# A change to a kernel

A Trainium2 kernel in raw Bass. Each change is traced through the code before it is run; then its result is given, and at the end why.

## The inputs

From the reference program:

~~~python
D_MODEL = 1024
BATCH = 1
SEQ = 256
DEPTH = 2
DEC_BATCH = 8
DEC_SEQ = 8
PAST_LEN = 2048
PAGE_SIZE = 128
HEAD_DIM = 64
N_HEADS = 8
N_KV_HEADS = 2
GROUP = N_HEADS // N_KV_HEADS
ATTN_DIM = N_HEADS * HEAD_DIM
KV_DIM = N_KV_HEADS * HEAD_DIM
WINDOW = 128
ATTN_SCALE = HEAD_DIM ** -0.5
CONV_DIM = 256
CONV_WIDTH = 3
N_MEM = 256
MEM_HEADS = 4
MEM_DIM = MEM_HEADS * HEAD_DIM
N_BRANCH = 3
IN_DIM = ATTN_DIM + 2 * KV_DIM + 3 * CONV_DIM + MEM_DIM + N_BRANCH * D_MODEL
D_FF = 2816
N_EXPERTS = 8
TOP_K = 2
N_DENSE = (DEPTH + 1) // 2
N_MOE = DEPTH // 2
ALPHA = (2 * DEPTH) ** 0.25
BETA = (8 * DEPTH) ** -0.25
LN_EPS = 1e-5
kernel_name = "hybrid_swa_sink_shortconv_memxattn_moe_deepnorm_step"
~~~

The reference program's inputs, by name, type and shape:

~~~text
x_prompt: float32 [1, 256, 1024]
x_sample: float32 [8, 8, 1024]
mem_prompt: float32 [1, 256, 1024]
cache_win_k: float32 [2, 8, 128, 2, 64]
cache_win_v: float32 [2, 8, 128, 2, 64]
cache_conv: float32 [2, 8, 2, 256]
cache_mem_k: float32 [2, 8, 256, 4, 64]
cache_mem_v: float32 [2, 8, 256, 4, 64]
w_in: float32 [2, 1024, 4864]
conv_w: float32 [2, 3, 256]
sink: float32 [2, 8]
p_attn: float32 [2, 512, 1024]
p_conv: float32 [2, 256, 1024]
p_mem: float32 [2, 256, 1024]
w_o: float32 [2, 1024, 1024]
w_mem_k: float32 [2, 1024, 256]
w_mem_v: float32 [2, 1024, 256]
ln1_g: float32 [2, 1024]
ln1_b: float32 [2, 1024]
ln2_g: float32 [2, 1024]
ln2_b: float32 [2, 1024]
ffn_w_gate: float32 [1, 1024, 2816]
ffn_w_up: float32 [1, 1024, 2816]
ffn_w_down: float32 [1, 2816, 1024]
router_w: float32 [1, 1024, 8]
router_b: float32 [1, 8]
exp_w_gate: float32 [1, 8, 1024, 2816]
exp_w_up: float32 [1, 8, 1024, 2816]
exp_w_down: float32 [1, 8, 2816, 1024]
~~~

## The kernel

This version passes the check below. Parts that the changes do not touch are left out, as marked.

~~~python
from contextlib import ExitStack
import concourse.bass as bass
from concourse import mybir
F32 = mybir.dt.float32
F32R = mybir.dt.float32r
BF16 = mybir.dt.bfloat16
I32 = mybir.dt.int32
U32 = mybir.dt.uint32
ALU = mybir.AluOpType
ACT = mybir.ActivationFunctionType
AX = mybir.AxisListType.X
P = 128
D = 1024
KD = D // P
NP = 256
NB = 8
TS = 8
NS = NB * TS
T = NP + NS
HD = 64
NEG = -1.0e30
SCALE = HD ** -0.5
ALPHA = 4 ** 0.25
EPS = 1e-5
FF = 2816
NBLK = FF // 256
KF = FF // P
DOWN_K = ((0, 8), (8, 16), (16, KF))
# ... lines 29 to 40 left out
TILES = ((0, 128), (128, 128), (256, 64))
# ... lines 42 to 59 left out
        at, width = HIDDEN[h]
# ... lines 61 to 111 left out
    after = {0: [], 1: [("event", "memk", 0, 0)], 3: []}
# ... lines 113 to 124 left out
        after[w].sort(key=lambda x: 3 if x[0] == "event" and x[1] != "probs" else order[x[0]])
# ... lines 126 to 153 left out
def build_trunk(nc, A, O):
    with ExitStack() as ctx:
# ... lines 156 to 171 left out
        def sem(name):
            return ctx.enter_context(nc.semaphore(name))
# ... lines 174 to 180 left out
        ident = take("ident", [P, P])
        mean_of_at = place["at"]
        mean_of = take("mean_of", [P, P])
# ... lines 184 to 189 left out
        small = take("small", [P, 64])
        eps = take("eps", [P, 1])
        rb = take("rb", [NE, 1])
        std_at = place["at"]
        std = take("std", [P, T])
# ... lines 195 to 211 left out
        qT = take("qT", [P, 4, NP])
        qS = take("qS", [P, NB, 4, TS])
        qmT = take("qmT", [P, 2, NP])
        qm_diag = take("qm_diag", [P, 2, NB, 32])
        kvT = take("kvT", [P, 2, T])
        uext = take("uext", [P, 2, NP + 2 + NB * (TS + 2)])
# ... lines 218 to 236 left out
        xstage = at("xstage", [P, 3, D], F32, mix_at)
        mstage = at("mstage", [P, 2, D], F32, mix_at + 12288)
        mTh = at("mTh", [P, KD, NP], F32R, oah_at)
        mTl = at("mTl", [P, KD, NP], F32R, oah_at + 8192)
        mtok = at("mtok", [P, 2, 2, 256], F32, mix_at + 36864)
        vstage = at("vstage", [76, P], F32, mix_at + 40960)
        hTh = at("hTh", [P, 22, T], F32R, mix_at)
        hTl = at("hTl", [P, 22, T], F32R, mix_at + 4 * 22 * T)
        silu = at("silu", [P, 2, 2, T], F32, mix_at + 8 * 22 * T)
        hfull = at("hfull", [P, 2, 2, T], F32, mix_at + 8 * 22 * T + 16 * T)
# ... lines 247 to 256 stand in the diff
        xtokl = take("xtokl", [P, 2, D], F32R)
        xsam = take("xsam", [P, D], F32R)
        xel = take("xel", [P, KD, 2 * P], F32R)
        acc = take("acc", [P, 3, D])
        heh = take("heh", [P, 14, P], F32R)
# ... lines 262 to 264 left out
        ygh = take("ygh", [P, 2, D], F32R)
        ygl = take("ygl", [P, 2, D], F32R)
# ... lines 267 to 271 left out
        pair = take("pair", [P, 3, 4])
# ... lines 273 to 294 left out
        yraw = [nc.alloc_sbuf_tensor_at(f"yraw{j}", [P, D], F32, offset=ygh_at + 4 * D * j) for j in range(2)]
        place_tmp, place_row, share = top[:, :, 0:2], top[:, :, 2:4], top[:, :, 4:6]
        place_idx, token_idx, rank_e, limit = topi[:, :, 0:2], topi[:, :, 2:4], chosen, cnt[:, 0:1]
        row_at = [rows_at + 4 * D * i for i in range(5)] + [rows_at]
        rows = [nc.alloc_sbuf_tensor_at(f"rows{i}", [P, D], F32, offset=o) for i, o in enumerate(row_at)]
        slots_in = [nc.alloc_sbuf_tensor_at(f"slots_in{j}", [P, D], F32, offset=rows_at + 4 * D * j) for j in range(2)]
        ybuf = nc.dram_tensor("ybuf", (ROUNDS * NE * P, D), F32).ap()
# ... lines 302 to 304 left out
        yout = at("yout", [P, 3, D], F32, scratch_at)
        junk = at("junk", [P, 3, D], F32, scratch_at + 4 * 3 * D)
# ... lines 307 to 311 left out
        zeros = at("zeros", [P, UNIT], F32, mem_kT_at)
        gain = at("gain", [P, D], F32, ring_at + 4 * UNIT)
        shift = at("shift", [P, D], F32, ring_at + 4 * UNIT + 4 * D)
        low_moe = low + [at(f"low{s}", [P, UNIT], F32R, ext_at + 4 * UNIT * (s - RING))
                         for s in range(RING, RING_MOE)]
# ... lines 317 to 324 stand in the diff
        lo_done = sem("lo_done")
        unit_done = sem("unit_done")
        zeroed = sem("zeroed")
        ld_x = [sem(f"ld_x{t}") for t in range(3)]
# ... lines 329 to 369 left out
        first_cp = sem("first_cp")
        shifted = sem("shifted")
        centered_late = sem("centered_late")
        x_full = sem("x_full")
        ahead = sem("ahead")
        summed = sem("summed")
        sq_summed = sem("sq_summed")
        mean_mm = sem("mean_mm")
        mean_cp = sem("mean_cp")
# ... lines 379 to 385 stand in the diff
        rstd_done = sem("rstd_done")
        normed = sem("normed")
        xh_done = sem("xh_done")
        x_new = sem("x_new")
# ... lines 390 to 399 left out
        rt_diff = sem("rt_diff")
        rt_exp = sem("rt_exp")
# ... lines 402 to 448 left out
        START = [(bank, k % 3, 4 * (k // 3)) for k, bank in enumerate((2, 3, 4, 5, 6, 7))]
        START += [(bank, k // 2, 4 * (k % 2)) for k, bank in enumerate((4, 5, 6, 7))]
# ... lines 451 to 483 left out
        def unit_source(u):
# ... lines 485 to 502 left out
            k0, k1 = DOWN_K[i % 3]
# ... lines 504 to 507 left out
        def _(sp):
# ... lines 509 to 533 left out
            def expert_unit(e, m):
                unit = EXPERT[m % NX]
                s = (m + MOE_FIRST) % RING_MOE
                if unit[0] == "d":
                    i = unit[1]
                    src = A["exp_w_down"][0][expert(e), 256 * i:256 * i + 256, :]
                    sp.dma_start(tiled(raw_moe[s], D), src.rearrange("o (k p) n -> p (o k) n", p=P)).then_inc(ld[s], 16)
# ... lines 541 to 583 left out
            for buf, name in ((gain, "ln2_g"), (shift, "ln2_b")):
                sp.dma_start(buf[:, :], A[name][1:2, :].to_broadcast([P, D])).then_inc(ld_gb, 16)
            for t, (t0, tn) in enumerate(TILES):
                sp.wait_ge(fin_cp, t + 1)
                dst = (O["y_prompt"][0, t0:t0 + tn, :] if t < 2
# ... lines 589 to 592 left out
        def _(pool):
            steps = [0]
            def link(ins):
                steps[0] += 1
                ins.then_inc(pchain, 1)
                pool.wait_ge(pchain, steps[0])
            link(pool.memset(ident[:, :], 0.0))
            pool.affine_select(out=ident[:, :], in_=ident[:, :], compare_op=ALU.not_equal, fill=1.0,
                               base=0, pattern=[[-1, P]], channel_multiplier=1).then_inc(const, 1)
            pool.memset(mean_of[:, :], 1.0 / D).then_inc(const, 1)
# ... lines 603 to 607 left out
            pool.memset(eps[:, :], EPS).then_inc(const, 1)
# ... lines 609 to 612 left out
            for i, name in enumerate(("ln1_g", "ln1_b", "ln2_g", "ln2_b")):
# ... lines 614 to 627 left out
            for l in range(2):
                pool.dma_start(sink_p[:, l, :], A["sink"][l:l + 1, :].to_broadcast([P, 8])).then_inc(ld_const, 16)
                for kv in range(2):
                    for b in range(4):
                        pool.dma_start(
                            sink_s[32 * b:32 * b + 32, l, kv:kv + 1],
                            A["sink"][l, 4 * kv:4 * kv + 4].unsqueeze(1).to_broadcast([4, 8]).unsqueeze(2)
                        ).then_inc(ld_const, 16)
            for i, (buf, name) in enumerate(((mtok, "mem_k_prompt"), (mv, "mem_v_prompt"))):
# ... lines 637 to 641 left out
            def sums(L):
                st = stats[L % 2]
                for f in range(1, KD - 2):
                    if f == 1:
                        pool.wait_ge(shifted, 2 * L + 2)
                    else:
                        pool.wait_ge(resid, KD * L + f + 1)
                        pool.wait_ge(summed, 5 * L + f - 1)
                        pool.wait_ge(sq_summed, 5 * L + f - 1)
                    pool.tensor_tensor(st[:, S1, :], x[:, 0, :] if f == 1 else st[:, S1, :], x[:, f, :], ALU.add
                                       ).then_inc(summed, 1)
                    pool.wait_ge(squared, KD * L + f + 1)
                    pool.tensor_tensor(st[:, S2, :], st[:, SQ if f == 1 else S2, :], st[:, SQ + f % 2, :], ALU.add
# ... lines 655 to 661 stand in the diff
                if l == 1:
                    sums(1)
                    centre(1)
                    pool.wait_ge(unit_done, UNIT_OF[("fd", 0, NDOWN - 1)] + 1)
                    pool.memset(qm_diag[:, :, :, :], 0.0).then_inc(zeroed, 1)
# ... lines 667 to 682 left out
                for i, kind in enumerate("kv"):
# ... lines 684 to 720 left out
            link(pool.tensor_tensor(rb[:, :], rb[:, :], rb[:, :], ALU.subtract))
# ... lines 722 to 730 left out
            link(pool.tensor_tensor(rb[:, :], rb[:, :], rb[:, :], ALU.subtract))
            pool.wait_ge(xe_lo, loops * 4 + 12)
            link(pool.tensor_tensor(rb[:, :], rb[:, :], rb[:, :], ALU.subtract))
# ... lines 734 to 744 left out
        def _(act):
            def hi(n):
# ... lines 747 to 752 left out
                act.activation(high[n % HI_RING][:, columns(n)], raw[n % RING][:, columns(n)], ACT.Copy).then_inc(hi_done, 1)
            def hi_moe(step, m):
# ... lines 755 to 757 left out
                act.activation(high[(N_DENSE + m) % HI_RING][:, :], raw_moe[s][:, :], ACT.Copy).then_inc(hi_done, 1)
            def start_part(k):
                act.wait_ge(start_tr, k + 1)
                bank, t, f = START[k]
                t0, tn = TILES[t]
                src = ps[:, bank, :].rearrange("p (f t) -> p f t", t=P)[:, :, 0:tn]
                act.activation((xh if k < X_STARTS else mTh)[:, f:f + 4, t0:t0 + tn], src, ACT.Copy).then_inc(start_hi, 1)
            for h, done in ((0, first_hi), (1, hi_done)):
# ... lines 766 to 768 left out
                act.activation(high[0][:, HALVES[h]], raw[0][:, HALVES[h]], ACT.Copy).then_inc(done, 1)
            hi(1)
            act.wait_ge(const, CONSTS)
            def memory():
                for k in range(X_STARTS, len(START)):
                    start_part(k)
                for n, u in enumerate(MEM_UNITS):
                    hi(UNIT_OF[u] + AHEAD)
                    if n in (1, 2):
                        l = n - 1
                        act.wait_ge(mkT_tr, l + 1)
                        act.activation(mkT[:, l, :, :], ps[:, 4 + l, :].rearrange("p (a m) -> p a m", m=256),
                                       ACT.Copy).then_inc(mkT_cp, 1)
            def event_copy(l, e):
                kind, g, r = e
                act.wait_ge(tr_mm, l * N_EVENTS + EVENT_NO[e] + 1)
                if kind == "memk":
                    act.activation(mem_kT[:, 2 * r:2 * r + 2, :, :],
                                   ps_tr[:, :, :].rearrange("p b (a m) -> p b a m", m=256), ACT.Copy).then_inc(tr_cp, 1)
                elif kind == "kvtok":
# ... lines 789 to 792 left out
                    act.activation(uext[:, :, NP + 2:].rearrange("p f (b t) -> p f b t", t=TS + 2)[:, :, :, 0:2],
                                   ps_tr[:, 0, 384:416].rearrange("p (f b r) -> p f b r", f=2, r=2),
                                   ACT.Copy).then_inc(tr_cp, 1)
                elif kind == "conv":
                    act.activation(uout[:, :], ps_tr[0:18, 0, 0:256], ACT.Copy).then_inc(tr_cp, 1)
                elif kind == "wink":
                    act.activation(win_kT[:, :, :], ps_tr[:, :, :].rearrange("p b (s m) -> p (b s) m", m=P),
                                   ACT.Copy).then_inc(tr_cp, 1)
                else:
# ... lines 802 to 804 left out
                    if jk == "smem":
                        act.activation(pT[:, :, 0:128], ps_tr[:, :, 0:128], ACT.Copy).then_inc(tr_cp, 1)
                    elif jk == "pmem" or (jk == "pwin" and ji[0] == 1):
                        act.activation(pT[:, :, :], ps_tr[:, :, :], ACT.Copy).then_inc(tr_cp, 1)
                    elif jk == "pwin":
                        act.activation(pT[:, 0, :], ps_tr[:, 0, :], ACT.Copy).then_inc(tr_cp, 1)
                    else:
                        act.activation(pT[:, 0, :], ps_tr[:, 0, :], ACT.Copy)
                        act.activation(pT[0:64, 1, :], ps_tr[0:64, 1, :], ACT.Copy).then_inc(tr_cp, 1)
            def exps(l, j):
# ... lines 815 to 823 left out
                for g in range(n):
                    src, scale = (sc, 1.0) if win else (ps_sc, SCALE)
                    last = act.activation(sc[:, g, 0:w], src[:, g, 0:w], ACT.Exp, bias=small[:, 8 + g:9 + g],
                                          scale=scale, accum_out=small[:, 16 + g:17 + g])
                if win:
                    last = act.activation(small[:, 24:28], small[:, 12:16], ACT.Exp)
                last.then_inc(exp_done, 1)
            def by_token(l, j):
                act.wait_ge(pvt_mm, 2 * l + JOBS[j][1] + 1)
                act.activation(otok[:, :], ps[:, 3, 0:256], ACT.Copy).then_inc(pvt_cp, 1)
            def o_copy(l, j):
                act.wait_ge(pv_mm, l * NJ + j + 1)
                for high_part, _, view, src in attention_out(j):
                    last = act.activation(view(high_part), src, ACT.Copy)
                last.then_inc(o_hi, 1)
            def z_copy(l, f):
# ... lines 840 to 842 left out
                if 2 <= f < 6:
                    for a in range(2):
                        head = 2 * (f - 2) + a
                        kv, g = head // 4, head % 4
                        to, of = slice(64 * kv, 64 * kv + 64), slice(64 * a, 64 * a + 64)
                        act.activation(qT[to, g, :], src[of, 0:NP], ACT.Copy)
                        last = act.activation(qS[to, :, g, :], src[of, NP:T].rearrange("p (b t) -> p b t", t=TS), ACT.Copy)
                elif 6 <= f < 8:
                    last = act.activation(kvT[:, f - 6, :], src, ACT.Copy)
                elif 8 <= f < 14:
                    last = act.activation(hbc[:, f - 8, :], src, ACT.Copy)
                elif f < 2:
                    p = f
                    act.wait_ge(zeroed, 2 * l + 2)
                    act.activation(qmT[:, p, :], src[:, 0:NP], ACT.Copy)
                    for a in range(2):
                        h = slice(64 * a, 64 * a + 64)
                        last = act.activation(qm_diag[h, p, :, (2 * p + a) * 8:(2 * p + a) * 8 + 8],
                                              src[h, NP:T].rearrange("p (b t) -> p b t", t=8), ACT.Copy)
                else:
                    g = (f - 14) % 8
                    if f >= 22:
                        act.wait_ge(merge_done, l * len(MERGES)
                                    + MERGE_NO[("pconv" if f < 30 else "pmem", g)] + 1)
                    last = act.activation(gate[:, g, :], src, ACT.Tanh, scale=0.5)
# ... lines 868 to 874 stand in the diff
                else:
                    act.wait_ge(resid, KD * L + f + 1)
                    act.wait_ge(sq_summed, 5 * L + max(f - 2, 1))
                act.activation(stats[L % 2][:, SQ + f % 2, :], x[:, f, :], ACT.Square).then_inc(squared, 1)
            def layer_norm(L, split, vec):
                sq = sq_dense
                if L in (0, 2):
                    act.wait_ge(dma_mid, 16 * (8 + 20 * (L // 2 + 1)))
# ... lines 883 to 892 stand in the diff
                for f in range(KD):
                    act.wait_ge(normed, KD * L + f + 1)
                    g, b = vecs[:, vec + f:vec + f + 1], vecs[:, vec + 16 + f:vec + 17 + f]
                    out, done = (x, x_done) if not split else (xh, xh_done) if f < 2 else (x, x_full)
                    act.activation(out[:, f, :], sq[:, f, :], ACT.Identity, scale=g, bias=b).then_inc(done, 1)
                    if split and f >= 3:
                        rounded(f - 1)
                if split:
                    rounded(KD - 1)
            def mixer(l):
                units = layer_units(l)
                for i, u in enumerate(units):
                    n = UNIT_OF[u]
                    hi(n + AHEAD)
                    if u[0] == "z":
                        z_copy(l, 2 * u[2])
                        z_copy(l, 2 * u[2] + 1)
                        if u[2] == 7:
                            act.wait_ge(conv_done, l + 1)
                            act.activation(och[:, :, :], hbc[:, 4:6, :], ACT.Copy).then_inc(och_done, 1)
# ... lines 913 to 923 left out
                    if u[0] == "pattn":
                        for f in range(4 * u[2], 4 * u[2] + 4):
                            act.wait_ge(merge_done, l * len(MERGES) + MERGE_NO[("pattn", f)] + 1)
                            act.activation(xh[:, f, :], merged[:, f, :], ACT.Copy, scale=0.5).then_inc(mh_done, 1)
                    if u[0] == "wo" and u[2] >= 1:
# ... lines 929 to 933 left out
            layer_norm(0, True, 0)
            for i in range(NBLK):
                for half in range(2):
                    hi(UNIT_OF[("fg" if half == 0 else "fu", 0, i)] + AHEAD)
                    if half == 0 and i >= 1:
                        act.wait_ge(ff_h, i)
                        act.activation(hTh[:, 2 * i - 2:2 * i, :], hfull[:, (i - 1) % 2, :, :], ACT.Copy).then_inc(ff_hi, 1)
# ... lines 941 to 946 left out
            act.activation(hTh[:, 2 * NBLK - 2:2 * NBLK, :], hfull[:, (NBLK - 1) % 2, :, :], ACT.Copy).then_inc(ff_hi, 1)
# ... lines 948 to 955 left out
            layer_norm(1, True, 32)
            mixer(1)
            layer_norm(2, False, 8)
            def xtok_hi(k):
                t, half = k % 3, slice(512 * (k // 3), 512 * (k // 3) + 512)
                act.wait_ge(xt_mm, k + 1)
                if t < 2:
                    act.activation(xtokh[:, t, half], ps[:, XT_BANK[k], :], ACT.Copy).then_inc(xt_hi, 1)
                else:
                    act.activation(xsam[:, half], ps[:, XT_BANK[k], :], ACT.Copy).then_inc(xt_hi, 1)
            def gathered(first, c, bank=7, scale=1.0 / ALPHA):
                act.wait_ge(gath_mm, first + (c + 1))
                act.activation(xeh[:, 2 * c:2 * c + 2, :], ps[:, bank, :].rearrange("p (f s) -> p f s", s=2 * P),
                               ACT.Copy, scale=scale).then_inc(xe_hi, 1)
            def hidden_hi(at, h):
                tiles = HIDDEN[h][1] // P
                act.wait_ge(e_tr, at + (h + 1))
                act.activation(heh[:, HID_TILE[h]:HID_TILE[h] + tiles, :],
                               ps[:, 6, 0:P * tiles].rearrange("p (f s) -> p f s", s=P), ACT.Copy).then_inc(e_hi, 1)
            act.wait_ge(rt_mm, 1)
            act.wait_ge(ld_const, CONST_LOADS + 32)
# ... lines 977 to 982 stand in the diff
                act.activation(acc[:, k % 3, half], ps[:, XT_BANK[k], :], ACT.Copy, scale=ALPHA).then_inc(acc_cp, 1)
            for k in range(3):
                residual(k)
            gathered(0, 0, FIRST_BANK[0], 1.0)
            for k in range(3, 6):
# ... lines 988 to 995 stand in the diff
                for m in range(NPAIR):
                    j, n = divmod(m, NX)
                    if not final or m + AHEAD < NPAIR:
                        hi_moe(step, m + AHEAD)
# ... lines 1000 to 1007 left out
                    if n == NX - 1 and not final:
                        act.wait_ge(unit_done, step * NPAIR + (N_DENSE + m + 1))
                        if not first:
                            act.wait_ge(y_stored, before * 32 + 16 * (j + 1))
                        act.activation(yraw[j][:, :], ps[:, 0:2, :].rearrange("p b n -> p (b n)"), ACT.Copy).then_inc(y_out, 1)
                    if n == NX - 1 and final:
# ... lines 1014 to 1016 left out
                        act.activation(ygh[:, j, :], ps[:, 0:2, :].rearrange("p b n -> p (b n)"), ACT.Copy,
                                       scale=gs[:, j:j + 1]).then_inc(y_hi, 1)
            pair_of_experts(0, first=True)
# ... lines 1020 to 1025 left out
            act.activation(row_f[:, 2:3], eps[:, 0:1], ACT.Sqrt)
            def total_of(t):
                act.wait_ge(acc_done, 2 * t + 2)
                act.activation(yout[:, t, :], acc[:, t, :], ACT.Copy, accum_out=stat[:, t, 0:1]).then_inc(sum_done, 1)
            def deviation(t):
                act.wait_ge(mean_done, t + 1)
                act.activation(junk[:, t, :], acc[:, t, :], ACT.Square, bias=stat[:, t, 1:2],
                               accum_out=stat[:, t, 2:3]).then_inc(sq_sum, 1)
                act.wait_ge(sq_sum, t + 1)
                act.activation(stat[:, t, 3:4], stat[:, t, 2:3], ACT.Sqrt, scale=1.0 / D, bias=eps[:, 0:1]).then_inc(sdev_done, 1)
# ... lines 1036 to 1042 left out
        def _(dve):
            links = [0]
            def link(ins):
                links[0] += 1
                ins.then_inc(chain, 1)
                dve.wait_ge(chain, links[0])
            def lo_moe(step, m):
                s = (m + MOE_FIRST) % RING_MOE
                dve.wait_ge(hi_done, step * NPAIR + (N_DENSE + m + 1))
                dve.tensor_tensor(low_moe[s][:, :], raw_moe[s][:, :],
                                  high[(N_DENSE + m) % HI_RING][:, :].bitcast(F32), ALU.subtract).then_inc(lo_done, 1)
            def lo(n):
# ... lines 1055 to 1059 left out
                dve.tensor_tensor(low[n % RING][:, cols], raw[n % RING][:, cols],
                                  high[n % HI_RING][:, cols].bitcast(F32), ALU.subtract).then_inc(lo_done, 1)
            def start_part(k):
                bank, t, f = START[k]
                t0, tn = TILES[t]
                src = ps[:, bank, :].rearrange("p (f t) -> p f t", t=P)[:, :, 0:tn]
                high_part, low_part = (xh, xl) if k < X_STARTS else (mTh, mTl)
                dve.wait_ge(start_hi, k + 1)
                dve.tensor_tensor(low_part[:, f:f + 4, t0:t0 + tn], src,
                                  high_part[:, f:f + 4, t0:t0 + tn].bitcast(F32), ALU.subtract).then_inc(start_lo, 1)
            for h, (before_it, done) in enumerate(((first_hi, first_lo), (hi_done, lo_done))):
# ... lines 1071 to 1073 left out
                dve.tensor_tensor(low[0][:, HALVES[h]], raw[0][:, HALVES[h]],
                                  high[0][:, HALVES[h]].bitcast(F32), ALU.subtract).then_inc(done, 1)
            lo(1)
            def masks():
# ... lines 1078 to 1082 left out
                for bg in range(2):
                    first, last_key = row_f[:, 2:3], row_f[:, 3:4]
# ... lines 1085 to 1105 left out
            def scores(l, j):
# ... lines 1107 to 1109 left out
                if kind in ("smem", "pmem"):
# ... lines 1111 to 1113 left out
                    dve.tensor_scalar(small[:, 8:8 + n], small[:, 0:n], -SCALE, None, ALU.mult).then_inc(sc_cp, 1)
# ... lines 1115 to 1131 left out
                link(dve.tensor_reduce(small[:, 0:n], sc[:, 0:n, 0:w], AX, ALU.max))
                link(dve.tensor_scalar(small[:, 4:4 + n], small[:, 0:n], -1.0, None, ALU.mult))
                v = lambda c: small[:, c:c + 4].rearrange("p (a b) -> p a b", b=2)
                link(dve.tensor_tensor(v(8), v(4), nsink, ALU.min))
                dve.tensor_tensor(v(12), v(8), nsink, ALU.subtract).then_inc(sc_cp, 1)
            def normalise(l, j):
# ... lines 1138 to 1140 left out
                den = small[:, 16:16 + n]
                if kind in ("pwin", "swin"):
                    link(dve.tensor_tensor(den, den, small[:, 24:28], ALU.add))
                link(dve.reciprocal(small[:, 20:20 + n], den))
                dve.tensor_tensor(sc[:, 0:n, 0:w], sc[:, 0:n, 0:w],
                                  small[:, 20:20 + n].unsqueeze(2).to_broadcast([P, n, w]), ALU.mult).then_inc(probs, 1)
            def o_low(l, j):
                dve.wait_ge(o_hi, l * NJ + j + 1)
                for bh, bl, view, src in attention_out(j):
                    last = dve.tensor_tensor(view(bl), src, view(bh).bitcast(F32), ALU.subtract)
                last.then_inc(o_lo, 1)
            def conv(l):
# ... lines 1153 to 1156 left out
                smp = lambda s: uext[:, :, NP + 2:].rearrange("p f (b t) -> p f b t", t=TS + 2)[:, :, :, s:s + TS]
                bt = lambda a: a[:, :, NP:T].rearrange("p f (b t) -> p f b t", t=TS)
                link(dve.tensor_tensor(uext[:, :, 2:NP + 2], c_gate[:, :, 0:NP], h[:, :, 0:NP], ALU.mult))
                for f in range(2):
                    link(dve.tensor_tensor(smp(2)[:, f], bt(c_gate)[:, f], bt(h)[:, f], ALU.mult))
                for f in range(2):
                    w = lambda j: vecs[:, 64 + 6 * l + 2 * j + f:65 + 6 * l + 2 * j + f]
                    for out, u in ((c_gate[:, f, 0:NP], lambda s: uext[:, f, s:s + NP]),
# ... lines 1165 to 1169 left out
            def last_rows(l):
                dve.tensor_copy(ulast[:, :, 0:2], uext[:, :, NP:NP + 2])
                dve.tensor_copy(ulast[:, :, 2:18].rearrange("p f (b r) -> p f b r", r=2),
                                uext[:, :, NP + 2:].rearrange("p f (b t) -> p f b t", t=TS + 2)[:, :, :, TS:TS + 2]
# ... lines 1174 to 1183 left out
            def merged_lo(l, f):
                dve.wait_ge(mh_done, KD * l + f + 1)
                dve.scalar_tensor_tensor(xl[:, f, :], merged[:, f, :], 0.5, xh[:, f, :].bitcast(F32),
                                         ALU.mult, ALU.subtract).then_inc(ml_done, 1)
            def shift_first(L):
                dve.wait_ge(first_cp, L + 1)
                for f in range(2):
                    dve.tensor_tensor(x[:, f, :], x[:, f, :], stats[L % 2][:, SHIFT, :], ALU.subtract).then_inc(shifted, 1)
            def centre_late(L, f):
                if f == KD - 1:
                    dve.wait_ge(squared, KD * L + KD)
                dve.tensor_tensor(x[:, f, :], x[:, f, :], stats[L % 2][:, MU, :], ALU.subtract).then_inc(centered_late, 1)
            def shift_ahead(L, f):
                dve.scalar_tensor_tensor(x[:, f, :], x[:, f, :], ALPHA, stats[L % 2][:, SHIFT, :], ALU.mult, ALU.subtract
# ... lines 1198 to 1201 left out
                else:
                    dve.wait_ge(ahead, 6 * L + f - 1)
                    dve.tensor_tensor(x[:, f, :], x[:, f, :], out, ALU.add).then_inc(resid, 1)
            def residual(l, f):
                n = l * len(OUTS) + OUT_NO[("wo", f)]
# ... lines 1207 to 1233 stand in the diff
                    dve.wait_ge(xh_done, KD * L + f + 1)
# ... lines 1235 to 1242 stand in the diff
                        low_part(f - 1)
                    if f >= 4:
                        low_part(f - 2)
                    if f < 2:
                        dve.wait_ge(normed, KD * L + f + 1)
                        dve.tensor_scalar(x[:, f, :], sq[:, f, :], vecs[:, vec + f:vec + f + 1],
                                          vecs[:, vec + 16 + f:vec + 17 + f], ALU.mult, ALU.add).then_inc(x_new, 1)
                if vec is not None:
                    low_part(KD - 2)
                    low_part(KD - 1)
            def mixer(l):
                pending = None
                for i, u in enumerate(layer_units(l)):
# ... lines 1256 to 1275 left out
                    if u == ("z", l, 8):
                        dve.wait_ge(och_done, l + 1)
                        dve.tensor_tensor(ocl[:, :, :], hbc[:, 4:6, :], och[:, :, :].bitcast(F32), ALU.subtract).then_inc(ocl_done, 1)
# ... lines 1279 to 1290 left out
                    if u[0] == "wo":
# ... lines 1292 to 1305 left out
            layer_norm(0, 0)
            def ffn_low(i):
                dve.wait_ge(ff_hi, i + 1)
                dve.tensor_tensor(hTl[:, 2 * i:2 * i + 2, :], hfull[:, i % 2, :, :],
                                  hTh[:, 2 * i:2 * i + 2, :].bitcast(F32), ALU.subtract).then_inc(ff_lo, 1)
# ... lines 1311 to 1341 left out
            def xtok_lo(k):
                t, half = k % 3, slice(512 * (k // 3), 512 * (k // 3) + 512)
                dve.wait_ge(xt_hi, k + 1)
                if t < 2:
                    dve.tensor_tensor(xtokl[:, t, half], ps[:, XT_BANK[k], :], xtokh[:, t, half].bitcast(F32),
                                      ALU.subtract).then_inc(xt_lo, 1)
                else:
                    dve.tensor_tensor(xsam[64:128, half], ps[64:128, XT_BANK[k], :], xsam[64:128, half].bitcast(F32),
                                      ALU.subtract).then_inc(xt_lo, 1)
# ... lines 1351 to 1356 left out
            dve.tensor_tensor(pair[:, :, 0:1], top[:, :, 1:2], top[:, :, 0:1], ALU.subtract).then_inc(rt_diff, 1)
# ... lines 1358 to 1380 left out
            def gate_columns(step):
# ... lines 1382 to 1385 left out
                dve.tensor_tensor(gsplit[:, :, :, 1], gcur[:, :, :], gsplit[:, :, :, 0].bitcast(F32),
                                  ALU.subtract).then_inc(gc_done, 1)
            def tokens_lo(first, c, bank=7, scale=1.0 / ALPHA):
                dve.wait_ge(xe_hi, first + (c + 1))
                dve.scalar_tensor_tensor(xel[:, 2 * c:2 * c + 2, :], ps[:, bank, :].rearrange("p (f s) -> p f s", s=2 * P), scale,
                                         xeh[:, 2 * c:2 * c + 2, :].bitcast(F32), ALU.mult, ALU.subtract).then_inc(xe_lo, 1)
# ... lines 1392 to 1404 left out
            dve.wait_ge(rt_exp, 1)
# ... lines 1406 to 1440 left out
            def hidden_lo(at, h):
# ... lines 1442 to 1444 left out
                dve.tensor_tensor(hel[:, to, :], ps[:, 6, 0:P * tiles].rearrange("p (f s) -> p f s", s=P),
                                  heh[:, to, :].bitcast(F32), ALU.subtract).then_inc(e_lo, 1)
            dve.wait_ge(acc_cp, 6)
            def pair_of_experts(step, before=0, first=False, final=False, next_final=False):
                for m in range(NPAIR):
# ... lines 1450 to 1477 left out
                    if n == NX - 1 and final:
                        dve.wait_ge(y_hi, j + 1)
                        dve.scalar_tensor_tensor(ygl[:, j, :], ps[:, 0:2, :].rearrange("p b n -> p (b n)"), gs[:, j:j + 1],
                                                 ygh[:, j, :].bitcast(F32), ALU.mult, ALU.subtract).then_inc(y_lo, 1)
# ... lines 1482 to 1492 left out
            def minus_mean(t):
                dve.wait_ge(sum_done, t + 1)
                dve.tensor_scalar(stat[:, t, 1:2], stat[:, t, 0:1], -1.0 / D, None, ALU.mult).then_inc(mean_done, 1)
# ... lines 1496 to 1520 left out
        def _(pe):
# ... lines 1522 to 1528 left out
            def start_part(k):
                bank, t, f0 = START[k]
# ... lines 1531 to 1540 left out
            def memory():
# ... lines 1542 to 1545 left out
                for n, u in enumerate(MEM_UNITS):
# ... lines 1547 to 1566 left out
                    if n == 2:
                        pe.wait_ge(ld_vec, 5 * 16)
                        pe.transpose(ps[:, 7, 0:76], vstage[:, :], ident[0:76, 0:76]).then_inc(start_tr, 1)
# ... lines 1570 to 1615 left out
            def scores(l, j):
# ... lines 1617 to 1627 left out
                elif kind == "pmem":
                    pe.wait_ge(mkT_cp, 2)
                    for s in (0, 2, 1, 3):
                        h = SEGMENT_HEADS[s]
                        r = slice(64 * (h % 2), 64 * (h % 2) + 64)
                        last = pe.matmul(ps_sc[:, s, :], qmT[r, h // 2, 128 * idx:128 * idx + 128],
                                         mkT[r, l, h // 2, :], start=True, stop=True)
                elif kind == "pwin":
                    n, gp = idx
                    for g in range(2):
                        for kv in range(2):
                            r = slice(64 * kv, 64 * kv + 64)
                            last = pe.matmul(ps_sc[:, 2 * kv + g, 0:128 * (n + 1)], qT[r, 2 * gp + g, 128 * n:128 * n + 128],
                                             kvT[r, 0, 0:128 * (n + 1)], start=True, stop=True)
                else:
                    pe.wait_ge(tr_cp, l * N_EVENTS + EVENT_NO[("wink", 0, 0)] + 1)
                    for kv in range(2):
                        r = slice(64 * kv, 64 * kv + 64)
                        for bg in range(2):
                            for b in range(4):
# ... lines 1648 to 1651 left out
                                last = pe.matmul(out[:, 128:192], q, kvT[r, 0, NP:T], start=True, stop=True)
                last.then_inc(sc_mm, 1)
            def values(l, j):
# ... lines 1655 to 1666 left out
                elif kind == "pmem":
                    pe.wait_ge(mem_cp, 3 + l)
                    for first in (0, 1):
                        for t in range(2):
                            for s in (first, first + 2):
# ... lines 1672 to 1690 left out
            def turn_values(l, j):
                pe.wait_ge(pvt_cp, 2 * l + JOBS[j][1] + 1)
                for p in range(2):
                    last = pe.transpose(ps[:, 3, 256 + 128 * p:256 + 128 * p + 128], otok[:, 128 * p:128 * p + 128], ident[:, :])
                last.then_inc(pv_mm, 1)
            def free_bank(l, q):
# ... lines 1697 to 1701 left out
                elif kind == "wo":
                    pe.wait_ge(resid, 16 * l + f + 1)
                else:
                    pe.wait_ge(merge_done, l * len(MERGES) + MERGE_NO[(kind, f)] + 1)
            def mean_tile(bank, tile, first, last):
                return pe.matmul(ps[:, bank, 0:T], mean_of[:, :], tile, start=first, stop=last)
# ... lines 1708 to 1741 stand in the diff
                    if n == 0:
                        pe.wait_ge(first_lo, 1)
                        wh, wl = high[0], low[0]
                    else:
                        wh, wl = weights(n)
                    if u[0] in ("z", "wo"):
# ... lines 1748 to 1753 left out
                    else:
                        tiles, kn, width = [(u[0], f) for f in range(KD)], 2, D
# ... lines 1756 to 1760 left out
                    side_by_side = i == 0 or u == ("wo", l, 0)
                    if side_by_side:
                        qs = [OUT_NO[tile] for tile in tiles]
                        for k in range(KD):
# ... lines 1765 to 1772 left out
                            for m in range(2):
                                if k == 0:
                                    free_bank(l, qs[m])
                                c = slice(256 * k + 128 * m, 256 * k + 128 * m + 128)
                                last = product(ps[:, (l * len(OUTS) + qs[m]) % 3, 0:T], wh[:, c], wl[:, c],
                                               xh[:, k, :], xl[:, k, :], k == 0, k == KD - 1)
                                if m == 0 and k == KD - 1:
                                    last.then_inc(out_mm, 1)
                    for m, tile in enumerate(() if side_by_side else tiles):
# ... lines 1782 to 1787 stand in the diff
                        if m < len(tiles) - 1:
                            last.then_inc(out_mm, 1)
                        if m == 0 and u == ("wo", l, 1):
                            first_mean(2 * l)
                    last.then_inc(unit_done, 1)
# ... lines 1793 to 1805 left out
            layer_norm(0)
            for i in range(NBLK):
                for half, kind in enumerate(("fg", "fu")):
# ... lines 1809 to 1815 left out
                    for m, k in order:
                        if i == 0 and half == 0 and m == 0:
                            pe.wait_ge(xl_done, k + 1)
                        c = slice(256 * k + 128 * m, 256 * k + 128 * m + 128)
# ... lines 1820 to 1822 left out
            for i in range(NDOWN):
                n = UNIT_OF[("fd", 0, i)]
                wh, wl = weights(n)
                p, (k0, k1) = i // 3, DOWN_K[i % 3]
                pe.wait_ge(ff_lo, k1 // 2)
# ... lines 1828 to 1833 stand in the diff
                                       k == 0, k == KF - 1)
                    if f % 2 == 0 and k1 == KF:
                        last.then_inc(down_mm, 1)
                    if i == 3 and f % 2 == 0:
                        first_mean(1)
                last.then_inc(unit_done, 1)
            layer_norm(1)
            mixer(1)
            layer_norm(2)
# ... lines 1843 to 1847 left out
            def turn(bank, cols, columns, tn, eye):
                last = pe.transpose(ps[0:tn, bank, cols], columns, eye)
                if tn < P:
                    last = pe.matmul(ps[tn:P, bank, cols], columns, eye, start=True, stop=True)
                return last
            def token_major(k):
                t0, tn = TILES[k % 3]
                for f in range(4):
                    last = turn(XT_BANK[k], slice(P * f, P * f + P), x[:, 4 * (k // 3) + f, t0:t0 + tn], tn, ident[:, :])
# ... lines 1857 to 1859 left out
            for t, (t0, tn) in enumerate(TILES):
                last = turn(1, slice(NE * t, NE * t + NE), logitT[:, t0:t0 + tn], tn, ident[0:NE, 0:NE])
# ... lines 1862 to 1866 left out
            for t, (t0, tn) in enumerate(TILES):
# ... lines 1868 to 1871 left out
            for t, (t0, tn) in enumerate(TILES):
# ... lines 1873 to 1876 left out
            def gather(c, bank):
                for f in range(2):
                    cols = slice(P * (2 * c + f), P * (2 * c + f) + P)
                    out = ps[:, bank, 2 * P * f:2 * P * f + 2 * P]
# ... lines 1881 to 1886 left out
            def turn_slots(c, bank):
                for f in range(2):
                    for j in range(2):
                        last = pe.transpose(ps[:, bank, 2 * P * f + P * j:2 * P * f + P * j + P],
                                            slots_in[j][:, P * (2 * c + f):P * (2 * c + f) + P], ident[:, :])
                last.then_inc(gath_mm, 1)
            def slots_of(j):
                pe.wait_ge(oh_done, 2)
                for t, (t0, tn) in enumerate(TILES):
                    last = pe.transpose(ps[:, SLOT_BANK[j], t0:t0 + tn], onehot[0:tn, t, j, :].bitcast(F32), ident[0:tn, 0:tn])
                last.then_inc(slot_mm, 1)
            def gates_of():
                for j in range(2):
                    for t, (t0, tn) in enumerate(TILES):
# ... lines 1901 to 1903 left out
            def scatter(out, g, j, first, last):
                half = slice(512 * (g % 2), 512 * (g % 2) + 512)
                tokens = slot[:, j, P * (g // 2):P * (g // 2) + P]
                pe.matmul(out, tokens, ygh[:, j, half], start=first, stop=False)
# ... lines 1908 to 2025 left out
~~~

## The check

Each version is built for the chip and then run in the instruction-level simulator with its race detector on. The run must end, and the outputs must be finite and agree with the reference within bounds. A version can fail by a data race, a semaphore race, a deadlock, NaN or inf, wrong values, a read of memory that it has not written, or a refusal by the build. The simulator fills memory that was never written with NaN and refuses most reads of bytes that still belong to an earlier tile.

## Change 1, to the kernel above

~~~diff
--- before.py
+++ after.py
@@ -247,10 +247,11 @@
         stats_at = (mix_at + 4 * KD * T, mix_at + 8 * 22 * T)
         stats = [at(f"stats{i}", [P, 6, T], F32, stats_at[i]) for i in range(2)]
         S1, S2, SQ, SHIFT, MU = 0, 1, 2, 4, 5
-        POOL_TILES = 4
-        KEEP_BUSY = 2
-        moments = small[:, 32:48].rearrange("p (c t) -> p c t", t=4)
-        TOKEN_MEAN, MEAN_SQ, DEV, RSTD = (moments[:, c, 0:3] for c in range(4))
+        POOL_TILES = (1, 2, 3, 4)
+        OWN_TILES = (0, 5, 6, 7)
+        KEEP_BUSY = 3
+        FOLD = T // 4
+        fold_mean, fold_sq, fold_dev, fold_rstd = (std[:, FOLD * i:FOLD * i + FOLD] for i in range(4))
         place["at"] = scratch_at
         rows_at = place["at"]
         xtokh = take("xtokh", [P, 2, D], F32R)
@@ -317,8 +318,11 @@
         ps = ctx.enter_context(nc.psum_tensor("ps", [P, 8, 512], F32))
         ps_sc = ps[:, 4:6, :].rearrange("p b (s w) -> p (b s) w", w=256)
         ps_tr = ps[:, 6:8, :]
-        MEAN, RSTD_BANK, BUSY, TOK_SQ, TOK_MEAN = 4, 5, 3, 6, 7
-        TOKENS = (0, 128, T - 128)
+        FIRST, BUSY, FOLD_SQ, FOLD_MEAN = 4, 5, 6, 7
+        MEAN = (3, 0, 3)
+        rstd = ps[:, 4:8, 0:FOLD]
+        def by_fold(tile):
+            return tile.rearrange("p (g c) -> p g c", c=FOLD)
         DOWN_BANK = (4, 5, 6, 7, 0, 1, 2, 3)
         ld = [sem(f"loaded{s}") for s in range(RING_MOE)]
         hi_done = sem("hi_done")
@@ -379,7 +383,7 @@
         var_done = sem("var_done")
         centered = sem("centered")
         squared = sem("squared")
-        tok_mm = sem("tok_mm")
+        fold_mm = sem("fold_mm")
         var_mm = sem("var_mm")
         rstd_mm = sem("rstd_mm")
         std_done = sem("std_done")
@@ -655,7 +659,7 @@
                                        ).then_inc(sq_summed, 1)
             def centre(L):
                 pool.wait_ge(mean_cp, L + 1)
-                for f in range(POOL_TILES):
+                for f in POOL_TILES:
                     pool.tensor_tensor(x[:, f, :], x[:, f, :], stats[L % 2][:, MU, :], ALU.subtract).then_inc(centered, 1)
             for l in range(2):
                 e0, j0 = l * N_EVENTS, l * NJ
@@ -868,7 +872,7 @@
                 last.then_inc(z_cp, 1)
             def first_mean(L):
                 act.wait_ge(first_mm, L + 1)
-                act.activation(stats[L % 2][:, SHIFT, :], ps[:, MEAN, 0:T], ACT.Copy, scale=4.0).then_inc(first_cp, 1)
+                act.activation(stats[L % 2][:, SHIFT, :], ps[:, FIRST, 0:T], ACT.Copy, scale=4.0).then_inc(first_cp, 1)
             def square(L, f):
                 if f < 2:
                     act.wait_ge(shifted, 2 * L + f + 1)
@@ -883,10 +887,10 @@
                 act.activation(row_f[:, 2:3], eps[:, 0:1], ACT.Sqrt)
                 square(L, KD - 2)
                 square(L, KD - 1)
+                act.wait_ge(var_done, L + 1)
+                act.activation(fold_dev, fold_dev, ACT.Sqrt, bias=eps[:, 0:1]).then_inc(std_done, 1)
                 act.wait_ge(mean_mm, L + 1)
-                act.activation(stats[L % 2][:, MU, :], ps[:, MEAN, 0:T], ACT.Copy).then_inc(mean_cp, 1)
-                act.wait_ge(var_done, L + 1)
-                act.activation(DEV, DEV, ACT.Sqrt, bias=eps[:, 0:1]).then_inc(std_done, 1)
+                act.activation(stats[L % 2][:, MU, :], ps[:, MEAN[L], 0:T], ACT.Copy).then_inc(mean_cp, 1)
                 def rounded(f):
                     act.wait_ge(x_full, (KD - 2) * L + f - 1)
                     act.activation(xh[:, f, :], x[:, f, :], ACT.Copy).then_inc(xh_done, 1)
@@ -977,6 +981,8 @@
             act.activation(logitT[:, :], ps[0:NE, 0, 0:T], ACT.Identity, bias=rb[:, 0:1]).then_inc(rt_bias, 1)
             for k in range(6):
                 xtok_hi(k)
+            act.wait_ge(rt_diff, 1)
+            act.activation(pair[:, :, 1:2], pair[:, :, 0:1], ACT.Exp).then_inc(rt_exp, 1)
             def residual(k):
                 half = slice(512 * (k // 3), 512 * (k // 3) + 512)
                 act.wait_ge(xt_lo, k + 1)
@@ -988,8 +994,6 @@
                 residual(k)
             for c in range(1, 4):
                 gathered(0, c, FIRST_BANK[c], 1.0)
-            act.wait_ge(rt_diff, 1)
-            act.activation(pair[:, :, 1:2], pair[:, :, 0:1], ACT.Exp).then_inc(rt_exp, 1)
             act.activation(row_f[:, 2:3], eps[:, 0:1], ACT.Copy).then_inc(e_silu, 1)
             def pair_of_experts(step, before=0, first=False, final=False):
                 act.activation(row_f[:, 3:4], eps[:, 0:1], ACT.Silu)
@@ -1207,27 +1211,24 @@
                 wait_out(dve, l, ("wo", f))
                 add_out(2 * l, f, ps[:, n % 3, 0:T])
             def layer_norm(L, vec):
-                by_tile = lambda bank: ps[:, bank, 0:6].rearrange("p (t c) -> p t c", c=2)[:, :, 0]
-                dve.wait_ge(tok_mm, L + 1)
-                link(dve.tensor_copy(TOKEN_MEAN, by_tile(TOK_MEAN)))
-                link(dve.tensor_tensor(MEAN_SQ, TOKEN_MEAN, TOKEN_MEAN, ALU.mult))
+                dve.wait_ge(fold_mm, L + 1)
+                link(dve.tensor_copy(fold_mean, ps[:, FOLD_MEAN, 0:FOLD]))
+                link(dve.tensor_tensor(fold_sq, fold_mean, fold_mean, ALU.mult))
                 dve.wait_ge(var_mm, L + 1)
-                dve.tensor_tensor(DEV, by_tile(TOK_SQ), MEAN_SQ, ALU.subtract).then_inc(var_done, 1)
+                dve.tensor_tensor(fold_dev, ps[:, FOLD_SQ, 0:FOLD], fold_sq, ALU.subtract).then_inc(var_done, 1)
+                dve.wait_ge(std_done, L + 1)
+                dve.reciprocal(fold_rstd, fold_dev).then_inc(rstd_done, 1)
                 dve.wait_ge(mean_cp, L + 1)
-                centre_late(L, POOL_TILES)
-                dve.wait_ge(std_done, L + 1)
-                link(dve.reciprocal(RSTD, DEV))
-                dve.scalar_tensor_tensor(std[:, 0:NP].rearrange("p (t c) -> p t c", c=P),
-                                         ident[:, :].unsqueeze(1).to_broadcast([P, 2, P]), float(D),
-                                         RSTD[:, 0:2].unsqueeze(2).to_broadcast([P, 2, P]), ALU.mult, ALU.mult)
-                dve.tensor_scalar(std[:, NP:T], ident[:, P - NS:P], RSTD[:, 2:3], float(D), ALU.mult, ALU.mult
-                                  ).then_inc(rstd_done, 1)
-                centre_late(L, POOL_TILES + 1)
+                centre_late(L, OWN_TILES[0])
                 dve.wait_ge(rstd_mm, L + 1)
                 sq = sq_dense
                 def normal(f):
-                    dve.wait_ge(centered if f < POOL_TILES else centered_late, POOL_TILES * L + f % POOL_TILES + 1)
-                    dve.tensor_tensor(sq[:, f, :], x[:, f, :], ps[:, RSTD_BANK, 0:T], ALU.mult).then_inc(normed, 1)
+                    if f in POOL_TILES:
+                        dve.wait_ge(centered, len(POOL_TILES) * L + POOL_TILES.index(f) + 1)
+                    else:
+                        dve.wait_ge(centered_late, len(OWN_TILES) * L + OWN_TILES.index(f) + 1)
+                    dve.scalar_tensor_tensor(by_fold(sq[:, f, :]), by_fold(x[:, f, :]), float(D), rstd, ALU.mult, ALU.mult
+                                             ).then_inc(normed, 1)
                 def low_part(f):
                     if f < 2:
                         dve.wait_ge(x_new, 2 * L + f + 1)
@@ -1235,8 +1236,8 @@
                     dve.tensor_tensor(xl[:, f, :], x[:, f, :], xh[:, f, :].bitcast(F32), ALU.subtract).then_inc(xl_done, 1)
                 for f in range(KD):
                     normal(f)
-                    if 2 <= f < KD - POOL_TILES:
-                        centre_late(L, POOL_TILES + f)
+                    if 2 <= f < 2 + len(OWN_TILES) - 1:
+                        centre_late(L, OWN_TILES[f - 1])
                     if vec is None:
                         continue
                     if f in (1, 2):
@@ -1708,34 +1709,40 @@
             def first_mean(L):
                 pe.wait_ge(resid, KD * L + 2)
                 for f in range(2):
-                    last = mean_tile(MEAN, x[:, f, :], f == 0, f == 1)
+                    last = mean_tile(FIRST, x[:, f, :], f == 0, f == 1)
                 last.then_inc(first_mm, 1)
-            def token_tile(bank, tile, first, last):
-                for t, t0 in enumerate(TOKENS):
-                    done = pe.matmul(ps[:, bank, 2 * t:2 * t + 2], tile[:, t0:t0 + P], mean_of[:, 0:2],
-                                     start=first and t == 0, stop=last and t == 2)
+            def fold_tile(bank, tile, first, last):
+                for g in range(4):
+                    done = pe.matmul(ps[32 * g:32 * g + 32, bank, 0:FOLD], mean_of[:, 0:32], tile[:, FOLD * g:FOLD * g + FOLD],
+                                     start=first, stop=last)
                 return done
+            def first_sums(L):
+                st = stats[L % 2]
+                pe.wait_ge(summed, 5 * L + 5)
+                mean_tile(MEAN[L], st[:, S1, :], True, False)
+                fold_tile(FOLD_MEAN, st[:, S1, :], True, False)
+                pe.wait_ge(sq_summed, 5 * L + 5)
+                fold_tile(FOLD_SQ, st[:, S2, :], True, False)
             def layer_norm(L):
                 st = stats[L % 2]
-                pe.wait_ge(summed, 5 * L + 5)
-                mean_tile(MEAN, st[:, S1, :], True, False)
-                token_tile(TOK_MEAN, st[:, S1, :], True, False)
                 pe.wait_ge(resid, KD * L + KD - 1)
-                mean_tile(MEAN, x[:, KD - 2, :], False, False)
-                token_tile(TOK_MEAN, x[:, KD - 2, :], False, False)
-                pe.wait_ge(sq_summed, 5 * L + 5)
-                token_tile(TOK_SQ, st[:, S2, :], True, False)
+                mean_tile(MEAN[L], x[:, KD - 2, :], False, False)
+                fold_tile(FOLD_MEAN, x[:, KD - 2, :], False, False)
                 pe.wait_ge(squared, KD * L + KD - 1)
-                token_tile(TOK_SQ, st[:, SQ + KD % 2, :], False, False)
+                fold_tile(FOLD_SQ, st[:, SQ + KD % 2, :], False, False)
                 pe.wait_ge(resid, KD * L + KD)
-                token_tile(TOK_MEAN, x[:, KD - 1, :], False, True).then_inc(tok_mm, 1)
-                mean_tile(MEAN, x[:, KD - 1, :], False, True).then_inc(mean_mm, 1)
+                fold_tile(FOLD_MEAN, x[:, KD - 1, :], False, True).then_inc(fold_mm, 1)
                 pe.wait_ge(squared, KD * L + KD)
-                token_tile(TOK_SQ, st[:, SQ + (KD - 1) % 2, :], False, True).then_inc(var_mm, 1)
+                fold_tile(FOLD_SQ, st[:, SQ + (KD - 1) % 2, :], False, True).then_inc(var_mm, 1)
+                mean_tile(MEAN[L], x[:, KD - 1, :], False, True).then_inc(mean_mm, 1)
                 for k in range(KEEP_BUSY):
                     mean_tile(BUSY, st[:, S1, :], True, True)
                 pe.wait_ge(rstd_done, L + 1)
-                mean_tile(RSTD_BANK, std[:, :], True, True).then_inc(rstd_mm, 1)
+                for g in range(4):
+                    r = slice(32 * g, 32 * g + 1)
+                    last = pe.matmul(rstd[:, g, :], mean_of[r, :], fold_rstd[r, :],
+                                     start=True, stop=True)
+                last.then_inc(rstd_mm, 1)
             def mixer(l):
                 for i, u in enumerate(layer_units(l)):
                     n = UNIT_OF[u]
@@ -1782,6 +1789,8 @@
                         q = OUT_NO[tile]
                         free_bank(l, q)
                         for k in range(kn):
+                            if u == ("wo", l, 3) and m == 1 and k == KD - 3:
+                                first_sums(2 * l)
                             c = slice(width * k + 128 * m, width * k + 128 * m + 128)
                             last = product(ps[:, (l * len(OUTS) + q) % 3, 0:T], wh[:, c], wl[:, c],
                                            ah[:, k, :], al[:, k, :], k == 0, k == kn - 1)
@@ -1828,6 +1837,8 @@
                 if i % 3 == 0 and p in (0, 2):
                     pe.wait_ge(ff_h, NBLK - 1 if p == 0 else NBLK)
                 for f in (2 * p, 2 * p + 1):
+                    if f == KD - 1 and k1 == KF:
+                        first_sums(1)
                     for k in range(k0, k1):
                         c = slice(256 * (k - k0) + 128 * (f % 2), 256 * (k - k0) + 128 * (f % 2) + 128)
                         last = product(ps[:, DOWN_BANK[f], 0:T], wh[:, c], wl[:, c], hTh[:, k, :], hTl[:, k, :],
~~~

### Trace

1. Hunks in order.
- H1: `POOL_TILES` becomes (1,2,3,4), `OWN_TILES` (0,5,6,7), `KEEP_BUSY` 3, `FOLD` = 80. Four views of `std`, 80 columns each, replace `moments`.
- H2: banks FIRST 4, BUSY 5, FOLD_SQ 6, FOLD_MEAN 7, `MEAN` (3,0,3); `rstd = ps[:, 4:8, 0:80]`.
- H3: `tok_mm` renamed `fold_mm`.
- H4: Pool centres tiles 1 to 4.
- H5: ScalarE `first_mean` reads bank 4 under a new name.
- H6: ScalarE Sqrt moves ahead of the MU copy, which reads `MEAN[L]`.
- H7, H8: the router Exp (`rt_diff`, `rt_exp`) moves ahead of the `residual` copies.
- H9, H10: VectorE `layer_norm` is rewritten; `normal` reads banks 4 to 7.
- H11: TensorE gains `fold_tile`, `first_sums`, and four K=1 matmuls into `rstd`.
- H12, H13: `first_sums` is called inside the last `wo` unit and the last down unit.

2. Arithmetic. `fold_tile` writes partitions 32g..32g+31, columns 0:80, with the mean over features of tokens 80g..80g+79. Partition 32g of `fold_rstd` then holds rstd for those tokens. The K=1 matmul gives `rstd[:, g, c]` = (1/D)·rstd[80g+c], and `normal` multiplies x by D and by that. `by_fold` gives [128,4,80], the shape of `rstd`. The product is right.

3. Accumulation bits. Each of the four fold matmuls starts with `start=first` in its own quadrant. The Trainium skill, "PSUM — Partial Sum Buffer", says a first matmul clears bits only in its bank and in the quadrants it writes, so the four groups do not disturb each other. Between `first_sums` and `layer_norm`, the products go to `n % 3` (wo) or `DOWN_BANK[7]` = 3 (down), not to 6 or 7. The four `rstd` matmuls are different row tiles (partitions 0, 32, 64, 96) writing four different banks, which is the arrangement that page requires.

4. Does `MEAN[L]` collide with a product? L=0, 2: bank 3, outside `n % 3`. L=1: bank 0 is `DOWN_BANK[4]`. `first_sums(1)` waits `summed >= 10`, the fifth add of `sums(1)`, f=5, which waited `resid >= 8+6`. The read of bank 0 for tile 4 raised `resid` to 13, so it is finished. Banks 6 and 7 (tiles 2, 3) are covered by the same count. Bank 3 is in use by tile 7, which is the reason L=1 avoids it.

5. Can `first_sums` block for ever? In wo unit 3, m=1 is tile 7. `summed >= 5L+5` needs `resid` for tile 5, produced by unit 2 and signalled earlier. In the down loop f=7, k1=KF is i=11; tile 5 finished at i=8. `sq_summed` needs `square(L,5)`; ScalarE's placement of those calls is left out (929 to 933, 948 to 955). TensorE now waits earlier, but only on tiles 0 to 5, and `hi(n+AHEAD)` waits are also left out.

6. BUSY moves to bank 5. For L=1 bank 5 is tile 1, read before `resid` 10; the dummy matmuls follow `pe.wait_ge(resid, KD*L+KD)`. For L=0, 2 banks 4:6 are `ps_sc`, used by attention whose results feed the wo product. The later `rstd` write to bank 5 is the same queue; between a full-array matmul and the row-tile matmul that follows it into one bank stands only `pe.wait_ge(rstd_done, L+1)`, which does not cover the dummies. The Trainium skill, "TensorE: Matmul & The Clock Gate", states that matmuls start and end in program order. The residual risk is likely small: one is a full-array matmul, the other a row-tile matmul.

7. `rstd` overwrites banks 6, 7 and 4. Bank 7 is read by `tensor_copy(fold_mean…)`, linked. Bank 6 is read by the subtract that increments `var_done`; ScalarE waits on it, increments `std_done`, VectorE waits, increments `rstd_done`, TensorE waits. Bank 4 was read by `first_mean`, ordered by `first_cp`, `shifted`, `squared`. All three are closed by that chain. VectorE reading bank 7 after `fold_mm` while TensorE writes 6, 3 or 0, and 5 touches different banks.

8. `std` views. `fold_sq` is linked before the subtract; Sqrt in place follows `var_done`; `reciprocal` follows `std_done`. The next layer's writes follow `fold_mm` of L+1, long after TensorE's read of `fold_rstd`. All 128 partitions are written, since four quadrants of columns 0:80 are filled.

9. Centring against the last readers of x. TensorE reads `x[:,7]` last in the `mean_tile` carrying `mean_mm`; ScalarE waits on it, then `mean_cp`, which Pool and VectorE both wait on. Tile 0 now is centred by VectorE: Pool read `x[:,0]` in `sums` f=1 (`summed` → TensorE → `mean_mm` → `mean_cp`), and `square(L,0)` precedes on the `squared` chain. Squares of 6 and 7 are awaited by TensorE before `mean_mm`, which now comes after `var_mm`.

10. Counts in `normal`, L=0. `centre_late(0)` gives `centered_late` 1. f=0 waits 1. f=1..4 wait `centered` 1..4. After f=2, 3, 4 (2 ≤ f < 5) come `OWN_TILES[1..3]` = 5, 6, 7, giving 2, 3, 4. f=5, 6, 7 wait 2, 3, 4. L=2: offsets 8, totals 12. Each wait is met by a single incrementing engine.

11. Who overwrites banks 4 to 7 and `MEAN[L]` next? `normal(7)` reads banks 4 to 7 last; before the change only bank 5 was read so late. After `layer_norm(0)` the first FFN unit waits `xl_done >= k+1`; its bank index is left out (1820 to 1822). `xl_done` 1 follows `normal(1)` only; a write to banks 4 to 7 at k=0 would race, but later units follow the wait for k=7, which implies `normal(7)`. After `layer_norm(1)`, `mixer(1)` starts in `n % 3`; if that includes bank 0, the MU copy is already done, since `xl_done` follows `mean_cp`. After `layer_norm(2)`, the router product goes to bank 0 and `token_major` to `XT_BANK`, whose values and waits are left out; `token_major(0)` reads x tiles 0 to 3 and would need only `x_done` for them unless the router has already waited for all eight, which its sum over features requires.

12. Moved Exp. ScalarE now waits `rt_diff` before `residual(k)` and `gathered`. VectorE's `xtok_lo` definition precedes the `rt_diff` line, and `dve.wait_ge(acc_cp, 6)` and `tokens_lo` come after it. Lines 1351 to 1356 are left out; of the printed lines before `rt_diff`, none waits on `acc_cp` or `xe_hi`. `top` depends on `rt_bias`, issued earlier on ScalarE. No cycle is visible.

13. Legality. `scalar_tensor_tensor` takes one PSUM input; the subtract also one. Operand partitions `r` match for both matmul operands, as the tile-position rule demands. Whether the builder accepts start partition 96 or K=1 in fp32, the Trainium skill does not say beyond naming 0/32/64/96 as positions. No SBUF is added.

14. Weighing. No printed line shows a certain fault. The riskiest new access is the `rstd` write over banks 6 and 7, closed by `pe.wait_ge(rstd_done, L + 1)`. Open possibilities are a later write to banks 4, 6 or 7 during `normal`, resting on unseen lines, and a refusal of the tiles at partition 96. The forecast is a pass.

Verdict before the run: it passes the check (chance of passing: 62 in 100).

### Result

The version passed the check. It also gave the right result on a Trainium2 chip.

## Why change 1 passed

A near version failed with a data race:

~~~text
PsumBankConflict: PSUM bank conflict (core 0): PE WRITE(ps) and the earlier PE WRITE(ps) both use PSUM bank 5, partitions 0-31, and nothing orders them: the earlier instruction is PE instruction #1801 and engine PE is only synchronized with PE instructions through #1796. PSUM collision: two Tensor Engine matmuls from different row tiles (stationary operands at SBUF partitions 0 and 32, tiling mode 32x128) write the same PSUM bank quadrant (partitions 0-127 and 0-127) without ordering. The PE array runs different row tiles of one tiling mode concurrently; on trn2 this is NRT error 1004 (PSUM_COLLISION) at 4 or more fp32 columns per matmul and silently wrong sums at 1-2 columns.
[cut]
~~~

From that version to this one (the hunks that bear on the fault; 6 others are left out):

~~~diff
--- before.py
+++ after.py
@@ -319,5 +319,9 @@
         ps_sc = ps[:, 4:6, :].rearrange("p b (s w) -> p (b s) w", w=256)
         ps_tr = ps[:, 6:8, :]
-        MEAN, RSTD_BANK, BUSY, FOLD_SQ, FOLD_MEAN = 4, 5, 3, 6, 7
+        FIRST, BUSY, FOLD_SQ, FOLD_MEAN = 4, 5, 6, 7
+        MEAN = (3, 0, 3)
+        rstd = ps[:, 4:8, 0:FOLD]
+        def by_fold(tile):
+            return tile.rearrange("p (g c) -> p g c", c=FOLD)
         DOWN_BANK = (4, 5, 6, 7, 0, 1, 2, 3)
         ld = [sem(f"loaded{s}") for s in range(RING_MOE)]
@@ -1224,5 +1228,5 @@
                     else:
                         dve.wait_ge(centered_late, len(OWN_TILES) * L + OWN_TILES.index(f) + 1)
-                    dve.scalar_tensor_tensor(sq[:, f, :], x[:, f, :], float(D), ps[:, RSTD_BANK, 0:T], ALU.mult, ALU.mult
+                    dve.scalar_tensor_tensor(by_fold(sq[:, f, :]), by_fold(x[:, f, :]), float(D), rstd, ALU.mult, ALU.mult
                                              ).then_inc(normed, 1)
                 def low_part(f):
@@ -1737,5 +1741,5 @@
                 for g in range(4):
                     r = slice(32 * g, 32 * g + 1)
-                    last = pe.matmul(ps[:, RSTD_BANK, FOLD * g:FOLD * g + FOLD], mean_of[r, :], fold_rstd[r, :],
+                    last = pe.matmul(rstd[:, g, :], mean_of[r, :], fold_rstd[r, :],
                                      start=True, stop=True)
                 last.then_inc(rstd_mm, 1)
~~~

The easiest place to break is the closing loop of TensorE's `layer_norm`. Its four K=1 matmuls take `mean_of[r, :]` and `fold_rstd[r, :]` at partitions 0, 32, 64 and 96, so they are four row tiles, issued with no wait between them.

The deciding rule is in the Trainium skill, "PSUM — Partial Sum Buffer": different row tiles must not write one bank at the same time. The message states the same rule and adds that row tiles of one tiling mode run concurrently.

The near version wrote `ps[:, RSTD_BANK, FOLD * g:FOLD * g + FOLD]` with `RSTD_BANK` 5. All four tiles landed in bank 5 on partitions 0-127. The message names bank 5 and stationary operands at partitions 0 and 32, which matches g = 0 and g = 1. Disjoint columns did not help; at 80 columns per matmul the message gives NRT error 1004 on trn2 (no chip run of that version is shown).

This version declares `rstd = ps[:, 4:8, 0:FOLD]` and writes `rstd[:, g, :]`, so tile g gets bank 4 + g. `normal` reads the four banks through `rstd` as [128, 4, 80], the shape that `by_fold` gives x and `sq`. Reusing banks 6 and 7 is ordered by `pe.wait_ge(rstd_done, L + 1)`, which follows VectorE's reads through `var_done` and `std_done`.

The trace in hindsight. Step 3 decided it: four row tiles, four different banks. Step 14 ranked the overwrite of banks 6 and 7 above that.

Step 11 is right in "`xl_done` 1 follows `normal(1)` only": by the printed conditions `low_part(0)` runs at f = 1, after `normal(0)` and `normal(1)`.

Steps 5, 11 and 12 rested on left-out lines: the placement of `square`, the FFN and `XT_BANK` banks, and the code before `rt_diff`.

The result settles that the build accepts K=1 at partition 96, that no wait cycle forms, and that the race detector reports nothing for the BUSY writes to bank 5 or for later writes to banks 4 to 7.

To carry over. When a change issues back-to-back matmuls of one tiling mode whose operands start at different SBUF partitions (0, 32, 64, 96), check that each row tile writes its own PSUM bank (or bank quadrant) or that a wait or an explicit drain separates them. Disjoint columns of one bank and TensorE program order do not suffice.
